# A change to a kernel

A Trainium2 kernel in raw Bass. Each change is traced through the code before it is run; then its result is given, and at the end why.

## The inputs

From the reference program:

~~~python
D_MODEL = 1024
BATCH = 1
SEQ = 512
DEPTH = 2
MIX_WIDTH = D_MODEL
MLA_WIDTH = D_MODEL // 2
SGU_WIDTH = D_MODEL // 4
POOL_WIDTH = D_MODEL // 4
MLA_HEADS = 4
V_HEAD = MLA_WIDTH // MLA_HEADS
QK_NOPE = 64
QK_ROPE = 32
QK_HEAD = QK_NOPE + QK_ROPE
Q_LORA = D_MODEL // 4
KV_LORA = D_MODEL // 8
ROPE_THETA = 10000.0
Q_BLOCK = 128
SGU_HEADS = 4
SGU_HEAD_DIM = SGU_WIDTH // SGU_HEADS
CHUNK = 128
POOL_WINDOWS = (2, 4, 8, 16)
POOL_GROUPS = len(POOL_WINDOWS)
POOL_GROUP_DIM = POOL_WIDTH // POOL_GROUPS
IN_WIDTH = Q_LORA + KV_LORA + QK_ROPE + 2 * SGU_WIDTH + POOL_WIDTH
FFN_HIDDEN = -(-8 * D_MODEL // (3 * 256)) * 256
EPS = 1e-6
N_MIXERS = 3
PLE_DIM = 256
D_FF = 4 * D_MODEL
RMS_EPS = 1e-6
SC_WIDTH = 3
ATTN_HEAD_DIM = 128
ATTN_HEADS_PER_GROUP = D_MODEL // ATTN_HEAD_DIM
DILATED_PATTERNS = ((128, 1), (512, 4), (2048, 16))
N_ATTN_GROUPS = len(DILATED_PATTERNS)
ROPE_THETA_2 = 500000.0
ROPE_DIM = ATTN_HEAD_DIM // 4
D_RNN = 1280
N_LRU_BLOCKS = 10
def setup_inputs(seed=0):
    out = dict(first_inputs(seed))
    for name, value in second_inputs(seed + 1).items():
        if name != "x":
            out[name + "_2"] = value
    return out
def setup_inputs(seed=0):
    import zlib
    import numpy as np
    out = dict(_drawn_inputs(seed))
    spreads = {}
    factors = {'g_mix_norm': 3.517,
     'g_q_lat': 8.0,
     'g_kv_lat': 4.245,
     'g_q_head': 7.304,
     'g_k_head': 7.752,
     'g_sgu_v': 46.781,
     'b_spatial': 34.461,
     'g_out_mla': 19.668,
     'g_out_sgu': 25.855,
     'g_out_pool': 30.512,
     'g_ffn_norm': 6.238,
     'norm_ple_2': 64.0,
     'norm_mix_2': 8.0,
     'norm_mlp_2': 8.0,
     'attn_w_qkv_2': 8.0,
     'attn_w_o_2': 8.0,
     'ple_w_gate_2': 3.58}
    for name, (base, spread) in spreads.items():
        noise = np.random.default_rng([zlib.crc32(name.encode()), seed]).standard_normal(out[name].shape)
        drawn = base * np.exp(spread * noise) if base else spread * noise
        out[name] = __import__('jax').numpy.asarray(drawn.astype(out[name].dtype))
    for name, factor in factors.items():
        out[name] = (out[name] * factor).astype(out[name].dtype)
    return out
~~~

## The kernel

This version passes the check below. Parts that the changes do not touch are left out, as marked.

~~~python
import math
from contextlib import ExitStack, contextmanager
import numpy as np
import concourse.bass as bass
from concourse import mybir
F32 = mybir.dt.float32
F32R = mybir.dt.float32r
BF16 = mybir.dt.bfloat16
I32 = mybir.dt.int32
ACT = mybir.ActivationFunctionType
ALU = mybir.AluOpType
P = 128
T = 512
D = 1024
DT = D // P
Q_LORA, KV_LORA, ROPE = 256, 128, 32
NOPE, QK_HEAD, V_HEAD, HEADS = 64, 96, 128, 4
# ... lines 18 to 23 left out
BLOCKS = 16
# ... lines 25 to 27 left out
TOK = T // P
LOW_PIECES = 4
HALF = T // 2
# ... lines 31 to 44 stand in the diff
    "ple":   dict(slabs=5, tiles=11, drains=(2, 2, 2, 2, 2, 2, 2, 3), hidden=0, squares=8, sums=1),
    "attn":  dict(slabs=40, tiles=46, drains=(13, 13, 13, 13, 7, 7, 8, 8), hidden=0, squares=8, sums=1),
    "final": dict(slabs=0, tiles=0, drains=(0, 0, 0, 0, 0, 0, 0, 1), hidden=0, squares=8, sums=1),
}
ORDER = [("mix", 0, "mix_norm"), ("ffn", 0, "ffn_norm"), ("mix", 1, "mix_norm"), ("ffn", 1, "ffn_norm"),
# ... lines 50 to 52 left out
class Phase:
    def __init__(self, kind, layer, gain, before):
        self.kind, self.layer = kind, layer
        self.gain = COLUMN_AT[gain] + layer * DT
        self.slab = before.slab + KINDS[before.kind]["slabs"] if before else 0
        self.tile = before.tile + KINDS[before.kind]["tiles"] if before else 0
        self.hidden = before.hidden + KINDS[before.kind]["hidden"] if before else 0
        self.norm = before.norm + 1 if before else 0
        self.squares = before.squares + KINDS[before.kind]["squares"] if before else 0
        self.sums = before.sums + KINDS[before.kind]["sums"] if before else 0
        self.from_psum = before is not None and before.kind != "ple"
        self.added_up = before.added_up + (DT if before.from_psum else 0) if before else 0
        self.drain = [a + b for a, b in zip(before.drain, KINDS[before.kind]["drains"])] if before else [0] * 8
# ... lines 66 to 80 left out
    at = 256 * n if n <= 4 else 1152 + 256 * (n - 5)
# ... lines 82 to 102 left out
        self.eng, self.sem, self.count, self.extra = eng, sem, 0, 0
# ... lines 104 to 114 left out
def build(nc, a):
    ctx = ExitStack()
    with ctx:
        def sb(name, shape, dt=F32, stack=ctx):
            return stack.enter_context(nc.sbuf_tensor(name, shape, dt))
        def sem(name):
            return ctx.enter_context(nc.semaphore(name))
# ... lines 122 to 131 left out
        rstd = sb("rstd", [P, T])
        rope = sb("rope", [P, 2, T])
        ident = sb("ident", [P, P])
# ... lines 135 to 141 stand in the diff
        with ExitStack() as s:
            hh2 = sb("mlp_high", [P, MLP_HALF, T], F32R, s)
            hl2 = sb("mlp_low", [P, MLP_HALF, T], F32R, s)
# ... lines 145 to 147 left out
        with ExitStack() as s:
            qk1 = sb("qk1", [P, 2 * HEADS, T], F32, s)
            vt1 = sb("v_tok1", [P, TOK, HEADS * V_HEAD], F32, s)
            lath = sb("lat_high", [P, 3, T], F32R, s)
            latl = sb("lat_low", [P, 3, T], F32R, s)
# ... lines 153 to 195 left out
        with ExitStack() as s:
            W = sb("work", [P, 8, T], F32, s)
# ... lines 198 to 209 left out
        ps = ctx.enter_context(nc.psum_tensor("psum", [P, 8, T], F32))
# ... lines 211 to 213 left out
        slab_done = sem("slab_done")
        tile_done = sem("tile_done")
        drained = [sem(f"drained{b}") for b in range(8)]
# ... lines 217 to 220 left out
        piece_high = sem("piece_high")
        piece_split = sem("piece_split")
# ... lines 223 to 228 stand in the diff
        x_summed = sem("x_summed")
        gate_scaled = sem("gate_scaled")
# ... lines 231 to 242 left out
        narrow_squares = sem("narrow_squares")
        narrow_summed = sem("narrow_summed")
# ... lines 245 to 298 left out
        def gcol(c, rows=P):
            return cols[0:rows, c:c + 1]
        def tile_end(ph, j):
            slab, tile = ph
            return (tile_done, tile + j // 2 + 1) if j % 2 == 0 else (slab_done, slab + j // 2 + 1)
        def out_run(p):
            return p.slab + KINDS[p.kind]["slabs"] - 4, p.tile + KINDS[p.kind]["tiles"] - 4
# ... lines 306 to 308 left out
            s, t = p.slab + KINDS[p.kind]["slabs"], p.tile + KINDS[p.kind]["tiles"] - (DT - 1)
            return [(tile_done, t + m + 1) for m in range(DT - 1)] + [(slab_done, s)]
        def turned_count(p, r):
            return p.drain[6 + r % 2] + (5 if r % 2 == 0 else 3) + r // 2 + 1
# ... lines 313 to 339 left out
        def _(sp):
# ... lines 341 to 343 left out
            sp.dma_start(cols[:], a["cols"]).then_inc(const_landed, 16)
# ... lines 345 to 367 left out
            for h in range(2):
                part = slice(h * HALF, (h + 1) * HALF)
                for m in range(DT):
                    sp.wait_ge(out_ready, DT * h + m + 1)
                    sp.dma_start(a["out"][m * P:(m + 1) * P, part], x[:, m, part]).then_inc(out_written, 16)
            sp.wait_ge(out_written, 16 * 2 * DT)
# ... lines 374 to 379 stand in the diff
                    part = slice(q * SLAB // LOW_PIECES, (q + 1) * SLAB // LOW_PIECES)
                    pool.wait_ge(piece_landed[n][q], 16)
# ... lines 382 to 406 left out
            def split_run(a, b):
# ... lines 408 to 410 left out
                with pool.Fori(a // 2, b // 2) as i:
                    for s in range(2):
                        pool.wait_ge(slab_done, i * 2 + (s - 1))
# ... lines 414 to 417 left out
            def windows(p):
                tt = pool.tensor_tensor
# ... lines 420 to 426 stand in the diff
                    else:
                        chain(tt(pb[:, 3:n], pa[:, 3:n], pa[:, 1:n - 2], ALU.add))
# ... lines 429 to 434 left out
            def pieces(n, highs, lows):
                s = n % 2
                for q in highs:
                    part = slice(q * SLAB // LOW_PIECES, (q + 1) * SLAB // LOW_PIECES)
                    if q == 0:
                        pool.wait_ge(slab_done, n - 1)
                        pool.wait_ge(stage_landed[s], 16 * (n // 2 - 1 + n % 2))
                        pool.nop(nofuse=True)
                    ins = pool.tensor_scalar(wh[:, s, part], stage[:, s, part], 1.0, 1.0, ALU.mult, ALU.mult)
                    if q == LOW_PIECES - 1:
                        ins.then_inc(high_written, 1)
                for q in lows:
# ... lines 447 to 449 left out
                    ins = pool.tensor_tensor(wl[:, s, part], stage[:, s, part], wh[:, s, part].bitcast(F32), ALU.subtract)
                    if q == LOW_PIECES - 1:
                        ins.then_inc(slab_split, 1)
# ... lines 453 to 459 left out
            def split_head(p, h):
                if h == 0:
                    pool.wait_ge(slab_done, p.slab + 36)
# ... lines 463 to 491 left out
        def _(pe):
            def triple(out, wa, wb, ra, rb, start, stop):
                pe.matmul(out, wa, ra, start=start, stop=False)
                pe.matmul(out, wa, rb, start=False, stop=False)
                return pe.matmul(out, wb, ra, start=False, stop=stop)
            def blk(s, b):
                return wh[:, s, b * P:(b + 1) * P], wl[:, s, b * P:(b + 1) * P]
            def tiles(t):
# ... lines 500 to 503 left out
            def take(p, b):
                at_least(pe, drained[b], p.drain[b] + used[b])
                used[b] += 1
            def start_phase(p):
                used[:] = [0] * 8
            sums = [0, 0]
            def rms_sum(p):
# ... lines 511 to 513 left out
                pe.wait_ge(squares_added, sums[0])
                pe.matmul(ps[:, 7, :], ones[:], W[:, ACC, :], start=True, stop=True).then_inc(summed, 1)
            def token_sum(p, b, tiles):
# ... lines 517 to 519 left out
                pe.wait_ge(squares_added, sums[0])
# ... lines 521 to 523 left out
            def spread_norm(p, b):
                take(p, b)
                pe.wait_ge(rstd_ready, p.sums + b)
# ... lines 527 to 530 left out
            def slab_two_tiles(s, banks, before, rh, rl):
                for m in range(2):
# ... lines 533 to 535 left out
                    last.then_inc(tile_done if m == 0 else slab_done, 1)
# ... lines 537 to 593 left out
            def up(p, j0, slabs, opening):
# ... lines 595 to 599 left out
                base = [p.drain[b] + used[b] for b in range(4)]
# ... lines 601 to 608 left out
            def out_projection(p, rh, rl, part_ready):
                j0 = KINDS[p.kind]["slabs"] - 4
                pe.wait_ge(slab_split, p.slab + j0 + 1)
                for ks in (range(0, 6), range(6, 8)):
                    for m in range(2):
# ... lines 614 to 619 left out
                        if ks[-1] == 7:
                            last.then_inc(tile_done if m == 0 else slab_done, 1)
# ... lines 622 to 630 left out
            def conv(p):
# ... lines 632 to 634 left out
                base = [p.drain[b] + used[b] for b in range(6)]
# ... lines 636 to 640 left out
                out_projection(p, tiles(hh2), tiles(hl2), lambda k: pe.wait_ge(hidden_low, p.hidden + k + 1))
            def half_sum(h, squares):
                pe.wait_ge(squares_added, sums[0] + squares)
# ... lines 644 to 663 left out
            def ple(p):
# ... lines 665 to 667 left out
                for m in range(8):
# ... lines 669 to 671 left out
                    last.then_inc(tile_done if m < 7 else slab_done, 1)
                for j in range(4):
                    pe.wait_ge(slab_split, p.slab + 2 + j)
                    if j == 0:
                        take(p, 0)
                        take(p, 1)
                        for k in range(8):
                            pe.wait_ge(x_low, 8 * p.norm + k + 1)
                            for m in range(2):
                                last = triple(ps[:, m, :], *blk((p.slab + 1) % 2, 2 * k + m), xh[:, k, :], xl[:, k, :],
                                              k == 0, k == 7)
                                if k == 7:
                                    last.then_inc(tile_done if m == 0 else slab_done, 1)
# ... lines 685 to 689 left out
                    for m in range(2):
# ... lines 691 to 694 left out
                        last.then_inc(tile_done if m == 0 else slab_done, 1)
            def turn_rstd(p, b):
                take(p, b)
                pe.wait_ge(rstd_ready, p.sums + 1)
# ... lines 699 to 701 left out
            narrow = [0]
            def turn_rstd_twice(p, b):
                take(p, b)
                pe.wait_ge(rstd_ready, p.sums + 1)
# ... lines 706 to 709 left out
            def narrow_sum(rows, at):
                n = narrow[0]
                pe.wait_ge(narrow_squares, n + 1)
                for c in range(TOK):
                    last = pe.matmul(ps[:, 6, at + c:at + c + 1], W[rows, n % 2, c * P:(c + 1) * P], ones[rows, 0:1],
# ... lines 715 to 720 stand in the diff
                first_slab(p, (0, 1))
                if L:
                    plain_slab(p, 1, (2, 3))
# ... lines 724 to 729 left out
                for c in range(TOK):
# ... lines 731 to 737 left out
                    last.then_inc(tile_done if c < 3 else slab_done, 1)
                    if c == 0:
                        take(p, 6)
                        for n, rows in enumerate([slice(0, P), slice(0, P), slice(0, P), slice(64, 96)]):
                            narrow_sum(rows, TOK * n)
# ... lines 743 to 745 left out
                for h in range(HEADS):
                    take(p, h % 2)
                    for kk in range(2):
                        last = triple(ps[:, h % 2, :], *blk(s, 2 * h + kk), lath[:, kk, :], latl[:, kk, :], kk == 0, kk == 1)
                    last.then_inc(tile_done, 1)
                    if h == 1:
# ... lines 752 to 771 stand in the diff
                        if k == 0:
                            if j % 2 == 0:
                                pe.wait_ge(slab_split, slab + 1)
                            take(p, j)
                        last = triple(ps[:, j, :], *blk(slab % 2, 2 * k + j % 2), xh[:, k, :], xl[:, k, :], k == 0, k == 7)
                        if k == 7:
                            last.then_inc(tile_done if j % 2 == 0 else slab_done, 1)
                def spread(h):
                    b = 7 - h % 2
                    pe.wait_ge(factors_ready, L * HEADS + h + 1)
                    take(p, b)
# ... lines 783 to 820 left out
                for t in range(steps + 2):
                    if t < steps:
                        h, i = divmod(t, TOK)
                        b = 4 + t % 2
                        if i == 0:
                            pe.wait_ge(head_ready, L * HEADS + h + 1)
                            fed = 7 - h % 2
                            pe.wait_ge(drained[fed], p.drain[fed] + (2 if fed == 7 else 4) + h // 2)
                        take(p, b)
                        pe.matmul(ps[:, b, 0:(i + 1) * P], qk1[0:QK_HEAD, 2 * h, i * P:(i + 1) * P],
                                  qk1[0:QK_HEAD, 2 * h + 1, 0:(i + 1) * P], start=True, stop=True).then_inc(scores_done, 1)
# ... lines 832 to 868 left out
                for m in range(4):
# ... lines 870 to 873 left out
                    last.then_inc(tile_done if m % 2 == 0 else slab_done, 1)
# ... lines 875 to 933 left out
            def attn(p):
                s0 = p.slab
                def half_slab(slab, m, rh, rl, ks, ready=None):
                    for k in ks:
# ... lines 938 to 940 left out
                        if k == 7:
                            last.then_inc(tile_done if m == 0 else slab_done, 1)
# ... lines 943 to 956 left out
                for batch in range(2):
# ... lines 958 to 964 left out
                    base = [p.drain[b] + used[b] for b in range(4)]
# ... lines 966 to 973 left out
                    for g in range(GROUPS):
                        for half in range(2):
                            if (g, half) == (2, 1):
                                pe.wait_ge(head_ready, MIX_HEADS + 24 * (batch + 1))
                                for b in range(4):
                                    pe.wait_ge(drained[b], p.drain[b] + used[b])
# ... lines 980 to 983 left out
                            for c in range(TOK):
# ... lines 985 to 1002 left out
                                if half == 1 and c < 3:
                                    last.then_inc(tile_done, 1)
                            last.then_inc(slab_done, 1)
                    for j in range(BATCH_HEADS):
                        H = H0 + j
                        if j < BATCH_HEADS - 1:
# ... lines 1009 to 1016 left out
                            if j == 0:
                                for b in (4, 5):
                                    pe.wait_ge(drained[b], p.drain[b] + used[b])
# ... lines 1020 to 1022 left out
                            if j == 0:
                                for b in (6, 7):
                                    pe.wait_ge(drained[b], p.drain[b] + used[b])
# ... lines 1026 to 1059 left out
                        plain_slab(p, j0 + 21, (6, 7), rh, rl)
            def final(p):
                take(p, 3)
# ... lines 1063 to 1068 stand in the diff
                programs[p.kind](p)
        @block.scalar
        def _(act):
            step = Chain(act, act_step)
            state = dict(sq=0, sums=0, landed=0)
# ... lines 1074 to 1077 left out
            def square(src, rows=P, p=None, m=None):
# ... lines 1079 to 1093 left out
            def root(b, n, rows=P):
                state["sums"] += 1
                act.wait_ge(summed, state["sums"])
                at_least(act, rstd_ready, state["sums"] - 1)
                act.activation(W[0:rows, ROOT, :], ps[0:rows, b, :], ACT.Sqrt, scale=1.0 / n,
                               bias=gcol(COLUMN_AT["eps"], rows)).then_inc(drained[b], 1)
# ... lines 1100 to 1103 left out
            def open_first(p):
                for m in range(DT):
                    act.wait_ge(*x_ready(p, None, m))
                    if m % 2:
                        at_least(act, x_low, m - 3)
                        act.activation(ps[:, 6 + m // 2 % 2, :], x[:, m, :], ACT.Copy, scale=gcol(p.gain + m)).then_inc(x_gained, 1)
                    act.activation(xh[:, m, :], x[:, m, :], ACT.Copy, scale=gcol(p.gain + m)).then_inc(x_scaled, 1)
# ... lines 1111 to 1116 left out
            def open_norm(p, before, first_square):
                for m in range(DT):
                    act.wait_ge(*x_ready(p, before, m))
                    act.activation(xh[:, m, :], x[:, m, :], ACT.Copy, scale=gcol(p.gain + m)).then_inc(x_scaled, 1)
                    if m >= first_square:
                        norm_square(p, m)
            def keep_sum(p, before, m):
# ... lines 1124 to 1126 left out
                act.activation(order(high_of(p, m)), src, ACT.Copy, scale=gcol(p.gain + m)).then_inc(x_scaled, 1)
# ... lines 1128 to 1140 left out
            def split_tile(dst, src, scale=1.0):
                act.activation(dst, src, ACT.Copy, scale=scale).then_inc(split_high, 1)
            def ffn(p):
                def pair(i, f0):
                    for m in range(2):
                        act.wait_ge(drained[m], i + (p.drain[m] + 1))
                        act.activation(W[:, 4 + m, :], W[:, m, :], ACT.Silu).then_inc(act_fn, 1)
                    for m in range(2):
                        act.wait_ge(product_ready, i * 2 + (p.hidden + m + 1))
                        act.activation(f0(m), W[:, 6 + m, :], ACT.Copy).then_inc(hidden_high, 1)
                act.wait_ge(rstd_ready, p.sums + 1)
                with act.Fori(0, FFN_TILES // 2) as i:
                    pair(i, lambda m: hh1[:, bass.ds(i * 2 + m, 1), :].rearrange("p a t -> p (a t)"))
            def mlp(p):
                if p.kind == "mlp":
                    load_p(p)
                for half in range(2):
                    h0 = p.hidden + 16 * half
                    with act.Fori(0, 8) as i:
                        for m in range(2):
                            act.wait_ge(product_ready, i * 2 + (h0 + m + 1))
                            act.activation(hh2[:, bass.ds(i * 2 + m, 1), :].rearrange("p a t -> p (a t)"),
                                           W[:, 6 + m, :], ACT.Copy).then_inc(hidden_high, 1)
# ... lines 1164 to 1168 left out
            def conv(p):
                for f in range(DT):
                    act.wait_ge(product_ready, p.hidden + f + 1)
                    act.activation(hh2[:, f, :], W[:, 6 + f % 2, :], ACT.Copy).then_inc(hidden_high, 1)
            def ple_projection(p):
                for m in range(DT):
                    act.wait_ge(*((tile_done, p.tile + m + 1) if m < 7 else (slab_done, p.slab + 1)))
                    act.activation(pj[:, m, :], ps[:, m, :], ACT.Copy).then_inc(drained[m], 1)
            def half_deviation(h):
                act.wait_ge(half_summed, h + 1)
                act.activation(stat[:, 4 * h:4 * h + 2], ps[:, 2 + h, 0:2], ACT.Sqrt, scale=1.0 / D, bias=col("eps")).then_inc(half_root, 1)
# ... lines 1180 to 1194 left out
            def ple_gate(p):
                following = PHASES[PHASES.index(p) + 1]
                if p.layer == 0:
                    act.wait_ge(slab_done, p.slab)
# ... lines 1199 to 1209 left out
            def mix_loads(p):
                act.wait_ge(slab_done, p.slab)
                mix_constants(load, p.layer)
            nsq = [0]
            def narrow_square(src, rows):
                n = nsq[0]
                at_least(act, narrow_summed, n - 1)
                act.activation(W[rows, n % 2, :], src, ACT.Square).then_inc(narrow_squares, 1)
                nsq[0] += 1
            def narrow_root(p, k, dst, src, n):
                act.wait_ge(var_ready, 3 * p.layer + k)
                act.activation(dst, src, ACT.Sqrt, scale=1.0 / n, bias=col("eps")).then_inc(var_root, 1)
            def mix(p):
                L = p.layer
                if L:
                    mix_loads(p)
                every, rot = slice(0, P), slice(64, 96)
                for j in range(3):
                    act.wait_ge(*tile_end((p.slab, p.tile), j))
                    narrow_square(ps[:, j, :], every)
                    gain = COLUMN_AT["q_lat"] + 2 * L + j if j < 2 else COLUMN_AT["kv_lat"] + L
# ... lines 1231 to 1234 left out
                act.wait_ge(*tile_end((p.slab, p.tile), 3))
                narrow_square(ps[rot, 3, :], rot)
                act.activation(kr[rot, :], ps[rot, 3, :], ACT.Copy, scale=cols[rot, COLUMN_AT["k_head"] + L:COLUMN_AT["k_head"] + L + 1]) \
                    .then_inc(kr_raw, 1)
                for c in range(TOK):
                    if c % 2 == 0:
                        act.wait_ge(*((tile_done, p.tile + 4) if c < 2 else (slab_done, p.slab + 3)))
                    ins = act.activation(W[:, 5, 0:256], ps[:, 4 + c // 2, (c % 2) * 256:(c % 2) * 256 + 256], ACT.Square,
                                         accum_out=nar[:, 64 + c:65 + c])
                    if c < TOK - 1:
                        step(ins)
                    else:
                        ins.then_inc(sgu_squares, 1)
# ... lines 1248 to 1265 stand in the diff
                    act.wait_ge(gate_ready, L * 2 + 2)
                    square_tiles([u[:, 0, :], u[:, 1, :]])
                def pool_scaled():
                    for f in range(2):
                        act.wait_ge(z_done, L * 4 + 1 + f)
# ... lines 1271 to 1277 stand in the diff
                between = {6: pool_scaled, 12: gate_squares, 14: pool_split}
                steps = HEADS * TOK
                for t in range(steps + 2):
                    if t < steps:
                        h, i = divmod(t, TOK)
                        n = (i + 1) * P
                        act.wait_ge(max_ready, L * steps + t + 1)
                        act.activation(W[:, t % 3, 0:n], W[:, t % 3, 0:n], ACT.Exp, scale=nar[:, 184 + t:185 + t],
# ... lines 1286 to 1300 left out
                for h in range(HEADS - 1):
                    act.wait_ge(drained[h % 2], p.drain[h % 2] + 4 + h // 2 + 1)
                    square_tiles([o1[:, h, :]])
                o_copy(p, HEADS - 1)
                act.wait_ge(drained[1], p.drain[1] + 6)
# ... lines 1306 to 1309 left out
            def o_copy(p, h):
                act.wait_ge(values_done, p.layer * HEADS + h + 1)
                act.activation(o1[:, h, :], ps[:, h % 2, :], ACT.Copy).then_inc(drained[h % 2], 1)
# ... lines 1313 to 1316 left out
            def attn(p):
                act.wait_ge(phase_landed, state["landed"])
                act.activation(mask2[:], mask_landing[:, 0:4 * P], ACT.Copy).then_inc(mask_ready, 1)
                act.activation(turn[:], mask_landing[:, 4 * P:], ACT.Copy).then_inc(mask_ready, 1)
                act.wait_ge(mask_ready, 2)
                def exponential(H, n):
# ... lines 1323 to 1327 left out
                    act.activation(tile, tile, ACT.Exp, scale=-1.0, bias=stat_of[:, 0:1], accum_out=stat_of[:, 1:2]).then_inc(tile_exp, 1)
# ... lines 1329 to 1331 left out
                def copy_turned(H, k):
# ... lines 1333 to 1335 left out
                    act.activation(pt2[:, k, 0:w], ps[:, 4 + k % 2, 0:w], ACT.Copy).then_inc(pair_copied[k], 1)
                for batch in range(2):
                    t0 = p.tile + 21 * batch + 12
                    s0 = p.slab + 18 * batch + 12
                    H0 = BATCH_HEADS * batch
                    for g in range(GROUPS):
# ... lines 1342 to 1344 left out
                        for c in range(TOK):
                            if (g, c) == (2, 3):
                                stats_exponential(H0)
                            act.wait_ge(*((tile_done, t0 + 3 * g + c + 1) if c < 3 else (slab_done, s0 + 2 * g + 2)))
                            if batch == 0:
                                act.wait_ge(drained[6], p.drain[6] + 1)
# ... lines 1351 to 1353 left out
                            act.activation(v2(g, c), ps[:, 4 + c, :], ACT.Copy, scale=stat[:, at:at + 1]).then_inc(drained[4 + c], 1)
# ... lines 1355 to 1371 left out
            act.wait_ge(ones_set, 1)
# ... lines 1373 to 1399 left out
        def _(dve):
# ... lines 1401 to 1500 left out
            def mlp(p):
# ... lines 1502 to 1504 left out
                for half in range(2):
                    h0, t0, s0 = p.hidden + 16 * half, p.tile + 15 * half, p.slab + 16 * half
# ... lines 1507 to 1524 left out
            def conv(p):
# ... lines 1526 to 1531 left out
                for j in range(DT // 2):
# ... lines 1533 to 1546 left out
                    for m in range(2):
# ... lines 1548 to 1550 left out
                        dve.wait_ge(drained[4 + m], p.drain[4 + m] + j + 1)
                        dve.sem_inc(product_ready, 1)
                        dve.wait_ge(hidden_high, p.hidden + f + 1)
                        tt(hl2[:, f, :], W[:, 6 + m, :], hh2[:, f, :].bitcast(F32), ALU.subtract).then_inc(hidden_low, 1)
            def last_gates(p, following, run, fn0):
# ... lines 1556 to 1579 left out
                for n, (m, part, b) in enumerate(LAST_TILES):
                    if n < 6:
                        dve.wait_ge(*tile_end(run, m))
# ... lines 1583 to 1604 left out
            def ple(p):
# ... lines 1606 to 1612 left out
                for m in range(DT + 1):
                    if m < DT:
                        dve.wait_ge(*tile_end(run, m))
# ... lines 1616 to 1625 left out
            def rotate(tile, r0, signal):
                rows = slice(r0, r0 + ROPE)
# ... lines 1628 to 1630 left out
                tt(tile[rows, :], W[rows, RSH, :], tile[rows, :], ALU.add).then_inc(signal, 1)
            def columns_of_rstd(p, b, dst):
# ... lines 1633 to 1635 left out
                dve.wait_ge(drained[b], p.drain[b] + 1)
            def apply(tile, gain, rs, n_signal=scaled):
                rows = tile.shape[0]
                return dve.scalar_tensor_tensor(out=tile, in0=tile, scalar=cols[0:rows, gain:gain + 1], in1=rs,
                                                op0=ALU.mult, op1=ALU.mult)
            def mix(p):
                L = p.layer
                sb0 = split_base_mix(p)
                d = p.drain
# ... lines 1645 to 1649 left out
                def low_of_latent(j):
                    gain = COLUMN_AT["q_lat"] + 2 * L + j if j < 2 else COLUMN_AT["kv_lat"] + L
# ... lines 1652 to 1664 left out
                if L == 0:
                    signed_tables()
                dve.wait_ge(kr_raw, L + 1)
# ... lines 1668 to 1674 stand in the diff
                step(tt(nar[:, 24:28], sl[:, 0:4], sl[:, 4:8], ALU.add))
                step(tt(nar[:, 24:28], nar[:, 24:28], r2, ALU.mult))
                dve.scalar_tensor_tensor(out=nar[:, 28:32], in0=sl[:, 8:12], scalar=float(Q_LORA // KV_LORA), in1=r2,
# ... lines 1678 to 1692 left out
                for c in range(TOK):
                    b = 4 + c // 2
                    ins = dve.scalar_tensor_tensor(out=vs[:, c, :], in0=ps[:, b, (c % 2) * 256:(c % 2) * 256 + 256],
                                                   scalar=nar[:, 80 + c:81 + c], in1=gsv[:], op0=ALU.mult, op1=ALU.mult)
                    if c % 2:
                        ins.then_inc(drained[b], 1)
                tt(spat[:], spat[:], tri[:].rearrange("p (a q) -> p a q", a=1).to_broadcast([P, 4, P]), ALU.mult) \
                    .then_inc(sgu_norm, 1)
                for h in range(HEADS):
                    dve.tensor_copy(qk1[64:96, 2 * h + 1, :], kr[64:96, :])
                for h in range(HEADS):
# ... lines 1704 to 1710 stand in the diff
                tt(by_head(nar[:, 104:120]), by_head(nar[:, 104:120]), over_heads(sl[:, 12:16]), ALU.add).then_inc(var_ready, 1)
                dve.wait_ge(var_root, 3 * L + 3)
                step(dve.reciprocal(nar[:, 152:184], nar[:, 120:152]))
                dve.scalar_tensor_tensor(out=by_head(nar[:, 184:200]), in0=by_head(nar[:, 152:168]), scalar=QK_HEAD ** -0.5,
# ... lines 1715 to 1717 left out
                for h in range(HEADS):
                    rep = pt1[:, h, 0:TOK * QK_HEAD].rearrange("p (c m) -> p c m", m=QK_HEAD)
                    for lo, hi, at in ((0, NOPE, 200), (NOPE, QK_HEAD, 216)):
                        src = nar[:, at + 4 * h:at + 4 * h + 4].rearrange("p (c a) -> p c a", a=1).to_broadcast([P, TOK, hi - lo])
# ... lines 1722 to 1728 stand in the diff
                    dve.wait_ge(factors_spread, L * HEADS + h + 1)
# ... lines 1730 to 1736 stand in the diff
                    dve.wait_ge(z_done, L * 4 + f + 3)
                    z = ps[:, 2 + f, :].rearrange("p (c q) -> p c q", q=P)
                    step(tt(z, z, bsp[:, f:f + 1, :].to_broadcast([P, TOK, P]), ALU.add))
# ... lines 1740 to 1742 left out
                def gate_sum():
                    accumulate(True)
                    accumulate(False)
                    state["acc_sum"] = state["sums"] + 1
                def pool_sum():
                    accumulate(True)
                    accumulate(False)
                    state["acc_sum"] = state["sums"] + 1
                def repeat_norm(b, n):
                    state["sums"] += 1
                    dve.wait_ge(summed, state["sums"])
# ... lines 1754 to 1760 stand in the diff
                        step(dve.scalar_tensor_tensor(out=slope, in0=root, scalar=-half, in1=root, op0=ALU.mult, op1=ALU.mult))
                        step(tt(slope, slope, mean, ALU.mult))
                        step(dve.scalar_tensor_tensor(out=root, in0=slope, scalar=sum_, in1=root, op0=ALU.add, op1=ALU.mult))
# ... lines 1764 to 1766 left out
                def scale_out(b, tiles, gain):
                    dve.wait_ge(norm_spread, 3 * L + b - 1)
                    for n, tile in enumerate(tiles):
                        apply(tile, gain + n, ps[:, b, :]).then_inc(scaled, 1)
                    state["scaled"] += len(tiles)
# ... lines 1772 to 1822 left out
            def attn(p):
                d = p.drain
                rows = slice(0, ROPE)
# ... lines 1826 to 1894 left out
                for batch in range(2):
                    t0, s0 = p.tile + 21 * batch, p.slab + 18 * batch
                    for part in range(2):
                        for n in range(12):
                            at = 12 * part + n
                            dve.wait_ge(*tile_end((s0, t0), at))
# ... lines 1901 to 1978 left out
def weight_stream(i):
    out = []
    block1 = []
    for l in range(2):
        w = i["w_in"][l]
        q, kv, r = Q_LORA, Q_LORA + KV_LORA, Q_LORA + KV_LORA + ROPE
        mix = [slab_of_two(w[:, 0:q]),
               slab_of_two(np.concatenate([w[:, q:kv], w[:, kv - 64:kv + 64]], 1)),
               slab_of_two(w[:, r + 256:r + 512])]
        small = np.zeros((P, BLOCKS, P), w.dtype)
        for h in range(HEADS):
# ... lines 1990 to 1996 stand in the diff
        ffn = [s for pair in zip(slabs_of_columns(i["w_gate"][l]), slabs_of_columns(i["w_up"][l])) for s in pair]
        block1 += mix + ffn + slabs_of_rows(i["w_down"][l])
    out += block1
    def mlp(l):
        s = []
        for half in range(2):
            c = slice(half * 2048, (half + 1) * 2048)
# ... lines 2004 to 2012 left out
        for part in range(2):
# ... lines 2014 to 2021 left out
    return np.stack(out)
def columns(i):
    def tiles(v):
        return np.asarray(v).reshape(-1, P).T
    def padded(v):
        return np.concatenate([v, np.zeros((2, P - QK_HEAD), np.float32)], 1).T
    row = np.arange(P)
    half = ROPE // 2
    f1 = (np.float32(1.0) / (10000.0 ** (np.arange(half) / half)).astype(np.float32)).astype(np.float32)
    f2 = (500000.0 ** (-2.0 * np.arange(half) / ROPE)).astype(np.float32)
    inv_freq = np.where(row < 64, f2[row % half], f1[row % half]).astype(np.float32)
# ... lines 2033 to 2038 stand in the diff
                 eps=np.full((P, 1), EPS, np.float32), half_pi=np.full((P, 1), math.pi / 2, np.float32),
                 inv_freq=inv_freq[:, None], sign=sign[:, None])
    for name, n in COLUMNS:
        assert parts[name].shape == (P, n), (name, parts[name].shape)
    return np.concatenate([parts[name] for name, _ in COLUMNS], 1)
def constants():
    q, k = np.arange(P)[:, None], np.arange(P)[None, :]
    d = q - k
    m = lambda keep: np.where(keep, 0.0, MASKED).astype(np.float32)
    diag = np.concatenate([np.zeros((P, T - P), np.float32), m(d >= 0)], 1)
    token = DIL * (np.arange(P) % 32) + np.arange(P) // 32
# ... lines 2050 to 2057 left out
    return dict(ident=np.eye(P, dtype=np.float32), tri=(q <= k).astype(np.float32), inv_count=inv_count, diag=diag, mask2=mask2)
# ... lines 2059 to 2079 left out
~~~

## The check

Each version is built for the chip and then run in the instruction-level simulator with its race detector on. The run must end, and the outputs must be finite and agree with the reference within bounds. A version can fail by a data race, a semaphore race, a deadlock, NaN or inf, wrong values, a read of memory that it has not written, or a refusal by the build. The simulator fills memory that was never written with NaN and refuses most reads of bytes that still belong to an earlier tile.

## Change 1, to the kernel above

~~~diff
--- before.py
+++ after.py
@@ -31,14 +31,14 @@
 LAST_TILES = [(m, slice(0, T), m) for m in range(6)] + \
     [(m, slice(h * HALF, (h + 1) * HALF), (6 if h == 0 else 0) + m - 6) for h in range(2) for m in (6, 7)]
 ROOT_GUESS = 0x5F1FFFF9
-COLUMNS = [("mix_norm", 16), ("ffn_norm", 16), ("q_lat", 4), ("kv_lat", 2), ("q_head", 2), ("k_head", 2),
+COLUMNS = [("mix_norm", 16), ("ffn_norm", 16), ("q_lat", 4), ("kv_lat", 2), ("q_head", 2), ("k_head", 2), ("k_nope", 2),
            ("out_mla", 8), ("out_sgu", 4), ("out_pool", 4), ("pool_scale", 4),
            ("norm_mix_2", 16), ("norm_mlp_2", 16), ("norm_ple_2", 16), ("norm_final", 8), ("conv", 24),
            ("eps", 1), ("half_pi", 1), ("inv_freq", 1), ("sign", 1)]
 COLUMN_AT = {name: sum(n for _, n in COLUMNS[:i]) for i, (name, _) in enumerate(COLUMNS)}
 N_COLUMNS = sum(n for _, n in COLUMNS)
 KINDS = {
-    "mix":   dict(slabs=10, tiles=22, drains=(7, 7, 9, 9, 14, 12, 14, 12), hidden=0, squares=16, sums=4),
+    "mix":   dict(slabs=10, tiles=20, drains=(7, 7, 8, 8, 14, 12, 14, 12), hidden=0, squares=16, sums=4),
     "ffn":   dict(slabs=33, tiles=29, drains=(12, 12, 12, 12, 1, 1, 1, 2), hidden=22, squares=8, sums=1),
     "conv":  dict(slabs=16, tiles=16, drains=(5, 5, 5, 5, 5, 5, 1, 2), hidden=8, squares=8, sums=1),
     "mlp":   dict(slabs=32, tiles=30, drains=(10, 10, 10, 10, 2, 2, 2, 3), hidden=32, squares=8, sums=1),
@@ -135,7 +135,7 @@
         ones = sb("ones", [P, P])
         cols = sb("cols_sb", [P, N_COLUMNS])
         stat = sb("stat", [P, 24])
-        sb("half_a_line", [P, 16])
+        halves = sb("halves", [P, 16])
         with ExitStack() as s:
             hh1 = sb("ffn_high", [P, FFN_TILES, T], F32R, s)
             hl1 = sb("ffn_low", [P, FFN_TILES, T], F32R, s)
@@ -223,6 +223,7 @@
         x_landed = [sem(f"x_landed{m}") for m in range(DT)]
         x_gained = sem("x_gained")
         ones_set = sem("ones_set")
+        halves_set = sem("halves_set")
         x_scaled = sem("x_scaled")
         x_low = sem("x_low")
         x_updated = sem("x_updated")
@@ -374,6 +375,14 @@
         @block.gpsimd
         def _(pool):
             pool.memset(ones[:], 1.0).then_inc(ones_set, 1)
+            for e in range(2):
+                for h in range(2):
+                    if (e, h) == (0, 0):
+                        pool.wait_ge(ones_set, 1)
+                    else:
+                        pool.wait_ge(halves_set, 2 * e + h)
+                    pool.memset(halves[64 * h:64 * h + 64, e:e + 1], float(e == h)).then_inc(halves_set, 1)
+            pool.wait_ge(halves_set, 4)
             def split_pieces(n):
                 s = n % 2
                 for q in range(LOW_PIECES):
@@ -420,7 +429,7 @@
                 for f in range(2):
                     chain(pool.memset(pin[:, f, 0:16], 0.0))
                     n = T + 16
-                    pool.wait_ge(drained[2 + f], p.drain[2 + f] + 4)
+                    pool.wait_ge(drained[2 + f], p.drain[2 + f] + 3)
                     chain(tt(pa[:, 1:n], pin[:, f, 1:n], pin[:, f, 0:n - 1], ALU.add))
                     if f == 0:
                         chain(tt(pb[64:P, 16:n], pa[64:P, 16:n], pa[64:P, 14:n - 2], ALU.add))
@@ -715,6 +724,14 @@
                                      start=True, stop=True)
                 last.then_inc(narrow_summed, 1)
                 narrow[0] += 1
+            def paired_sum(j):
+                n = narrow[0]
+                pe.wait_ge(narrow_squares, n + 1)
+                sums_of = ps[:, 6, 16 + 2 * TOK * j:16 + 2 * TOK * (j + 1)].rearrange("p (e c) -> p c e", c=TOK)
+                for c in range(TOK):
+                    last = pe.matmul(sums_of[:, c], W[:, n % 2, c * P:(c + 1) * P], halves[:, 0:2], start=True, stop=True)
+                last.then_inc(narrow_summed, 1)
+                narrow[0] += 1
             def mix(p):
                 L = p.layer
                 s0 = p.slab
@@ -752,20 +769,18 @@
                         take(p, 6)
                     if h >= 1:
                         narrow_sum(slice(0, QK_HEAD), TOK * (h - 1))
-                for h in range(HEADS):
-                    take(p, 2 + h % 2)
-                    triple(ps[:, 2 + h % 2, :], *blk(s, 8 + h), lath[:, 2, :], latl[:, 2, :], True, True).then_inc(tile_done, 1)
-                    if h == 0:
+                for j in range(HEADS // 2):
+                    take(p, 2 + j)
+                    triple(ps[:, 2 + j, :], *blk(s, 8 + j), lath[:, 2, :], latl[:, 2, :], True, True).then_inc(tile_done, 1)
+                    if j == 0:
                         narrow_sum(slice(0, QK_HEAD), TOK * 3)
-                    if h >= 2:
-                        narrow_sum(slice(0, NOPE), 16 + TOK * (h - 2))
                 for c in range(TOK):
                     take(p, 4 + c % 2)
                     triple(ps[:, 4 + c % 2, :], lath[:, 2, c * P:(c + 1) * P], latl[:, 2, c * P:(c + 1) * P],
                            wh[:, s, 12 * P:16 * P], wl[:, s, 12 * P:16 * P], True, True) \
                         .then_inc(tile_done if c < 3 else slab_done, 1)
                     if c in (0, 2):
-                        narrow_sum(slice(0, NOPE), 16 + TOK * (2 + c // 2))
+                        paired_sum(c // 2)
                 def input_steps(j, steps):
                     slab = s0 + 4 if j >= 2 else s0 + 5
                     for k in steps:
@@ -1063,6 +1078,7 @@
                 half_sum(1, 10)
                 half_turn(1)
             pe.wait_ge(ones_set, 1)
+            pe.wait_ge(halves_set, 4)
             programs = dict(mix=mix, ffn=ffn, conv=conv, mlp=mlp, ple=ple, attn=attn, final=final)
             for p in PHASES:
                 start_phase(p)
@@ -1248,18 +1264,25 @@
                 narrow_root(p, 1, nar[:, 32:40], nar[:, 24:32], Q_LORA)
                 narrow_root(p, 2, nar[:, 72:76], nar[:, 68:72], 256)
                 t0 = p.tile + 5
-                for n in range(2 * HEADS):
-                    part, h = divmod(n, HEADS)
-                    b = 2 * part + h % 2
-                    rows = slice(0, NOPE if part else QK_HEAD)
-                    act.wait_ge(tile_done, t0 + n + 1)
-                    narrow_square(ps[rows, b, :], rows)
-                    gain = COLUMN_AT["k_head" if part else "q_head"] + L
-                    act.activation(qk1[rows, 2 * h + part, :], ps[rows, b, :], ACT.Copy, scale=cols[rows, gain:gain + 1]) \
-                        .then_inc(drained[b], 1)
+                rows = slice(0, QK_HEAD)
+                for h in range(HEADS):
+                    act.wait_ge(tile_done, t0 + h + 1)
+                    narrow_square(ps[rows, h % 2, :], rows)
+                    gain = COLUMN_AT["q_head"] + L
+                    act.activation(qk1[rows, 2 * h, :], ps[rows, h % 2, :], ACT.Copy, scale=cols[rows, gain:gain + 1]) \
+                        .then_inc(drained[h % 2], 1)
+                for j in range(HEADS // 2):
+                    act.wait_ge(tile_done, t0 + HEADS + j + 1)
+                    narrow_square(ps[:, 2 + j, :], every)
+                    gain = COLUMN_AT["k_nope"] + L
+                    for e in range(2):
+                        half = slice(NOPE * e, NOPE * (e + 1))
+                        ins = act.activation(qk1[0:NOPE, 2 * (2 * j + e) + 1, :], ps[half, 2 + j, :], ACT.Copy,
+                                             scale=cols[half, gain:gain + 1])
+                    ins.then_inc(drained[2 + j], 1)
                 act.wait_ge(cols_ready, 2 * L + 1)
                 for c in range(TOK):
-                    act.wait_ge(*((tile_done, t0 + 8 + c + 1) if c < 3 else (slab_done, p.slab + 4)))
+                    act.wait_ge(*((tile_done, t0 + 6 + c + 1) if c < 3 else (slab_done, p.slab + 4)))
                     act.activation(vt1[:, c, :], ps[:, 4 + c % 2, :], ACT.Copy, scale=nar[:, 52 + c:53 + c]).then_inc(drained[4 + c % 2], 1)
                 narrow_root(p, 3, nar[:, 120:152], nar[:, 88:120], QK_HEAD)
                 def gate_squares():
@@ -1271,7 +1294,7 @@
                         act.activation(po[:, f, :], ps[:, 2 + f, :], ACT.Copy, scale=col("pool_scale", 2 * L + f)) \
                             .then_inc(drained[2 + f], 1)
                     for f in range(2):
-                        act.wait_ge(drained[2 + f], p.drain[2 + f] + 5)
+                        act.wait_ge(drained[2 + f], p.drain[2 + f] + 4)
                         square_tiles([po[:, f, :]])
                 def pool_split():
                     split_after(p, 3, mix_high[6:8], [po[:, 0, :], po[:, 1, :]])
@@ -1668,7 +1691,7 @@
                 rotate(kr, 64, kr_done)
                 dve.wait_ge(kr_done, L + 1)
                 dve.sem_inc(drained[3], 1)
-                dve.wait_ge(narrow_summed, 12 * L + 4)
+                dve.wait_ge(narrow_summed, 10 * L + 4)
                 sl = nar[:, 8:24]
                 dve.tensor_copy(sl, ps[:, 6, 0:16]).then_inc(drained[6], 1)
                 dve.wait_ge(drained[6], d[6] + 2)
@@ -1704,7 +1727,7 @@
                     dve.wait_ge(drained[h % 2], d[h % 2] + 2 + h // 2)
                     rotate(qk1[:, 2 * h, :], 64, head_ready)
                     dve.wait_ge(head_ready, L * HEADS + h + 1)
-                dve.wait_ge(narrow_summed, 12 * L + 12)
+                dve.wait_ge(narrow_summed, 10 * L + 10)
                 step(tt(by_head(nar[:, 88:104]), by_head(ps[:, 6, 0:16]), over_heads(nar[:, 56:60]), ALU.mult))
                 tt(by_head(nar[:, 104:120]), by_head(ps[:, 6, 16:32]), over_heads(nar[:, 60:64]), ALU.mult).then_inc(drained[6], 1)
                 dve.wait_ge(drained[6], d[6] + 3)
@@ -1722,7 +1745,7 @@
                         ins = dve.tensor_copy(rep[:, :, lo:hi], src)
                     ins.then_inc(factors_ready, 1)
                 for f in range(2):
-                    dve.wait_ge(*tile_end((p.slab + 4, p.tile + 16), f))
+                    dve.wait_ge(*tile_end((p.slab + 4, p.tile + 14), f))
                     tt(pin[:, f, 16:], ps[:, 2 + f, :], rstd[:], ALU.mult).then_inc(drained[2 + f], 1)
                 for h in range(HEADS):
                     b = 7 - h % 2
@@ -1730,7 +1753,7 @@
                     tt(qk1[0:QK_HEAD, 2 * h + 1, :], qk1[0:QK_HEAD, 2 * h + 1, :], ps[0:QK_HEAD, b, :], ALU.mult) \
                         .then_inc(drained[b], 1)
                 def u_input(j):
-                    dve.wait_ge(*tile_end((p.slab + 5, p.tile + 17), j))
+                    dve.wait_ge(*tile_end((p.slab + 5, p.tile + 15), j))
                     tt(u[:, j, :], ps[:, j, :], rstd[:], ALU.mult).then_inc(drained[j], 1)
                 def gate(f):
                     dve.wait_ge(drained[f], d[f] + 4)
@@ -1754,7 +1777,7 @@
                     at = 4 * b + 16
                     mean, root, slope = nar[:, 64:68], nar[:, at:at + 4], nar[:, 68:72]
                     dve.tensor_scalar(mean, ps[:, b, 0:TOK], 1.0 / n, EPS, ALU.mult, ALU.add).then_inc(drained[b], 1)
-                    dve.wait_ge(drained[b], d[b] + (12 if b == 4 else 7))
+                    dve.wait_ge(drained[b], d[b] + (12 if b == 4 else 6))
                     step(dve.tensor_scalar(root.bitcast(I32), mean.bitcast(I32), 1, None, ALU.arith_shift_right))
                     step(dve.tensor_scalar(root.bitcast(I32), root.bitcast(I32), -1, ROOT_GUESS, ALU.mult, ALU.add))
                     for half, sum_ in ((0.703952253, 1.68191391), (0.5, 1.5), (0.5, 1.5)):
@@ -1990,7 +2013,7 @@
             for kk in range(2):
                 small[:, 2 * h + kk, 0:QK_HEAD] = i["w_q_up"][l, kk * P:(kk + 1) * P, h * QK_HEAD:(h + 1) * QK_HEAD]
             c = h * (NOPE + V_HEAD)
-            small[:, 8 + h, 0:NOPE] = i["w_kv_up"][l, :, c:c + NOPE]
+            small[:, 8 + h // 2, NOPE * (h % 2):NOPE * (h % 2 + 1)] = i["w_kv_up"][l, :, c:c + NOPE]
             small[:, 12 + h, :] = i["w_kv_up"][l, :, c + NOPE:c + NOPE + V_HEAD]
         mix += [small.reshape(P, SLAB), slab_of_two(w[:, r + 512:r + 768]), slab_of_two(w[:, r:r + 256])]
         mix += slabs_of_columns(i["w_out"][l])
@@ -2033,6 +2056,7 @@
     sign = np.where(row % ROPE < half, -1.0, 1.0).astype(np.float32)
     parts = dict(mix_norm=tiles(i["g_mix_norm"]), ffn_norm=tiles(i["g_ffn_norm"]), q_lat=tiles(i["g_q_lat"]),
                  kv_lat=tiles(i["g_kv_lat"]), q_head=padded(i["g_q_head"]), k_head=padded(i["g_k_head"]),
+                 k_nope=np.concatenate([i["g_k_head"][:, 0:NOPE]] * 2, 1).T,
                  out_mla=tiles(i["g_out_mla"]), out_sgu=tiles(i["g_out_sgu"]), out_pool=tiles(i["g_out_pool"]),
                  pool_scale=tiles(i["pool_scale"]), norm_mix_2=tiles(i["norm_mix_2"]), norm_mlp_2=tiles(i["norm_mlp_2"]),
                  norm_ple_2=tiles(i["norm_ple_2"]), norm_final=tiles(i["norm_final_2"]), conv=tiles(i["sc_w_conv_2"][0]),
~~~

### Trace

1. Hunks in order.
- `COLUMNS` gains `("k_nope", 2)`; mix `tiles` 22 to 20, `drains` of banks 2 and 3 from 9 to 8.
- The pad `half_a_line` becomes the named buffer `halves`, [P, 16].
- New semaphore `halves_set`; four pool memsets of `halves`; a pool wait and a PE wait for 4.
- Pool wait on `drained[2 + f]` from +4 to +3.
- PE `paired_sum`: writes bank 6, columns 16 to 31.
- PE key loop: two tiles in banks 2 and 3 instead of four; `paired_sum` at c = 0 and 2.
- ACT: query loop, then key loop with two copies per tile; value wait `t0 + 8` to `t0 + 6`; pool output wait +5 to +4.
- DVE: `narrow_summed` 12L to 10L, with +12 becoming +10; tile bases 16/17 to 14/15; bank 2/3 norm wait 7 to 6.
- Host: packed `w_kv_up` blocks, `k_nope` column.

2. Tile count. First and second slabs give `tile_done` +1 each, and the token slab gives 3, so 5, which matches `t0 = p.tile + 5`. Queries 4 give 9; keys now 2 give 11; values 3 give 14. The pin wait uses `tile_end((p.slab + 4, p.tile + 14), f)`: f=0 waits tile 15, f=1 waits slab +5. Then `u_input` uses +15: tile 16. Four output tiles give 20, the new constant. ACT waits: query h=0 is t0+1, h=3 is t0+4; key j=0 is t0+5, j=1 is t0+6; values c=0..2 are t0+7..9, which is p.tile+12..14. All meet their own producers.

3. Drain count, bank 2 (bank 3 alike): latent or rope tile 1, key 2, pin 3, pooled output 4. The pool engine waits +3, exactly the pin write, and ACT waits +4, exactly its own `po` copy. A stale +4 in pool would have let it wait for a copy that depends on it; it was changed. The later uses each shift down by one: gate tile 5, mean 6, which is the new `repeat_norm` value. The phase total drops from 9 to 8. Bank 4 keeps 12 and banks 0 and 1 keep `d[f] + 4`. The PE side uses `take`, whose `used[b]` now rises once for the key tile, so its waits follow by themselves.

4. `narrow_summed`. PE per layer: 4 initial sums; in the query loop h = 1, 2, 3 sum queries 0, 1, 2; the key loop at j = 0 sums query 3; then two paired sums. Total 10, the DVE's `10 * L + 10`. ACT squares: 3 + 1 + 4 + 2 = 10, in the same order, so `n % 2` agrees on both sides, and 10 being even layer 1 starts at slot 0 too.

5. Could the slots deadlock? Square n waits for n-1 sums. Key 0 is n=8 and needs 7, ending with query 2, issued at h=3. Key 1 is n=9 and needs 8, query 3, issued after key tile 0. PE reaches `paired_sum(0)` after value tile c=0, whose bank 4 wait is on the earlier SGU drain, not on key squares. It then waits for 9 squares; ACT can supply this. `paired_sum(1)` comes after c=2, which takes bank 4 again and so needs ACT's first value copy. ACT reaches that copy after both key tiles and `cols_ready`, the latter from DVE work on the first 4 sums. For its last square ACT needs only 8 sums, already given. No cycle there.

6. Does `paired_sum` land in the right columns? The view is `(e c) -> p c e`, so column c of parity e is 16 + 8j + 4e + c. Head is 2j+e, so this equals 16 + 4·head + c, the old layout. j=0, c=0 writes 16 and 20; j=1, c=3 writes 27 and 31. Each matmul is start and stop by itself. The Trainium skill's PSUM page says a first matmul clears written-bits, not data, so earlier columns survive; nothing accumulates onto them. Columns are disjoint from the query sums in 0 to 15.

7. Operands of that matmul: stationary `W[:, n % 2, ...]` over 128 partitions. ACT writes it with `every`, all 128 rows, from a PSUM tile whose 128 rows are all produced, since `blk(s, 8 + j)` is a full block. No NaN row can meet a zero in `halves`. Moving `halves[:, 0:2]` is F32, K=128, N=2.

8. Who writes `halves`? Memset (e,h) writes partitions 64h.. of column e with 1 where e == h. Waits: ones_set 1, then halves_set 1, 2, 3 by `2 * e + h`. All four rectangles, columns 0 and 1, are covered. PE waits for 4 before any phase, closing the ordering across engines. Columns 2 to 15 are never read.

9. Key copies: input `ps[64:128, 2+j]`, output `qk1[0:64, ...]`. Is a partition shift legal? Starts are 64 and 0, both quadrant starts with 64 rows, and the scale starts with the input at 64. The Trainium skill does not forbid different start partitions for input and output on ScalarE; its Vector page explicitly models inputs and outputs in different quadrants. The residual risk is a builder check. Head for e: `2 * (2 * j + e) + 1` gives 1, 3, 5, 7, all four key slots.

10. Only the e=1 copy increments `drained`. Both copies read bank 2+j; may PE refill before e=0 finishes? The PSUM page calls the ScalarE queue strict FIFO, so the later copy's completion follows the earlier's. The refill is additionally a pin tile, far off.

11. Who orders these qk1 writes before DVE's `tt(qk1[0:QK_HEAD, 2 * h + 1, :], ...)`? DVE passes `var_root` 3L+3 first, incremented by `narrow_root(p, 3, ...)`, which stands behind all copies on ACT's FIFO. The rope rows 64:96 remain disjoint from rows 0:64.

12. For the head sums DVE reads bank 6 after the tenth sum of the layer, so no PE write of those sums overlaps there. ACT reading banks 2 and 3 while PE writes 4 and 5 is on different banks.

13. Host data. `8 + h // 2`, offset 64·(h%2): head 1 to block 8 columns 64:128, head 2 to block 9 columns 0:64; matches ACT's (j,e). `k_nope` is two (2,64) arrays joined to (2,128), transposed (128,2), passing the shape assert. The other columns are addressed by `COLUMN_AT` names. `kr` still uses `k_head`.

14. Space: columns 146 to 148, 8 bytes per partition; `halves` replaces an equal buffer. The total cannot be formed. One more semaphore; the count is not printed in full.

15. Lines 783 to 820, 832 to 868 and 1772 to 1822 are left out; an untouched literal on banks 2 or 3 there cannot be inspected. Every printed literal was carried over correctly. The riskiest new access is the shifted ACT copy from `ps[half, 2 + j, :]`, closed by `act.wait_ge(tile_done, t0 + HEADS + j + 1)` before and `var_root` after. The forecast is a pass.

Verdict before the run: it passes the check (chance of passing: 88 in 100).

### Result

The version passed the check. It also gave the right result on a Trainium2 chip.

## Why change 1 passed

A near version failed with a data race:

~~~text
RaceCondition: Serialization hazard (Pool instruction with Q7 core 0 writing SBUF partitions 64-79 then Pool instruction with Q7 core 4 writing SBUF partitions 64-79): the earlier instruction is Pool instruction #9 and engine Pool is only synchronized with Pool instructions through #8 when the current instruction issues; two Q7 cores both reading, or both writing, the same 16 SBUF partitions at the same time can corrupt data and hang the Pool engine (seen on trn2 hardware). Make the Pool engine wait for the earlier instruction's completion before it issues the current one.
Earlier instruction:
[cut]
~~~

From that version to this one:

~~~diff
--- before.py
+++ after.py
@@ -383,4 +383,5 @@
                         pool.wait_ge(halves_set, 2 * e + h)
                     pool.memset(halves[64 * h:64 * h + 64, e:e + 1], float(e == h)).then_inc(halves_set, 1)
+            pool.wait_ge(halves_set, 4)
             def split_pieces(n):
                 s = n % 2
~~~

The easiest place to break is the end of the `halves` set-up on the Pool queue. The last memset, (e, h) = (1, 1), writes `halves[64:128, 1:2]`. Its cores are counted from start partition 64, so core 0 writes partitions 64-79. A later Pool operation that starts at partition 0 reaches those partitions with core 4.

The added `pool.wait_ge(halves_set, 4)` makes Pool wait for that memset to complete. Inside the loop `pool.wait_ge(halves_set, 2 * e + h)` orders the four memsets, but the loop has no wait after the fourth.

The near version lacks only that line. Its message names Pool instruction #9, with Pool synchronized only through #8. #9 is the fourth `halves` memset. The later instruction is cut from the message; likely it is the first Pool compute instruction at start 0 in the splitting code.

The deciding rule comes from the message: two Q7 cores may not both be writing the same 16 partitions at once, even where the bytes differ. The GPSIMD page agrees that consecutive Pool instructions are no barrier between cores, though its warning is about stale reads. PE's own `pe.wait_ge(halves_set, 4)` orders PE's reads, not Pool's next instruction.

The trace in hindsight. The forecast was right. Steps 2 to 4 (tile, drain and sum counts) carried it; recounted, 20 tiles, 8 drains and 10 sums hold. Step 8 recounted the loop waits 1, 2, 3 and PE's 4, but never asked what follows the fourth memset on Pool, so the hazard that the near version shows was left unexamined, as was the reason for Pool's own final wait. Step 15 ranked the shifted ACT copy as riskiest instead. The result settles step 9's doubt about a builder check on that shift, and step 15's about untouched literals in left-out lines as far as these runs go. Step 10 infers completion order from the page's "strict FIFO"; step 14 left the space total open, and the build accepted it.

To carry over. When a change adds Pool instructions whose operands start at a partition other than 0, map each core from that start, and check that Pool itself waits for the last one before a Pool instruction with another start touches the same 16 partitions.
